# A change to a kernel

A Trainium2 kernel in Tile for eight cores. Each change is traced through the code before it is run; then its result is given, and at the end why.

## The inputs

From the reference program:

~~~python
D_MODEL = 2048
BATCH = 1
SEQ = 256
DEPTH = 1
N_META = 16
BLOCK = 128
PAD = BLOCK - N_META
EPS = 1e-6
NEG = -1e30
FOX_HEADS = 8
FOX_HEAD_DIM = D_MODEL // 16
FOX_WIDTH = FOX_HEADS * FOX_HEAD_DIM
CONV_CH = D_MODEL // 2
CONV_K = 3
GLA_HEADS = 4
GLA_DK = D_MODEL // 16
GLA_DV = D_MODEL // 8
GLA_RANK = 16
GLA_TAU = 16.0
D_FF = D_MODEL * 11 // 4
MLP_CONV_K = 3
SPLIT_SIZES = (FOX_WIDTH, FOX_WIDTH, FOX_WIDTH, FOX_HEADS,
               CONV_CH, CONV_CH, CONV_CH,
               GLA_HEADS * GLA_DK, GLA_HEADS * GLA_DK, GLA_HEADS * GLA_DV, GLA_HEADS * GLA_DV, GLA_RANK,
               D_MODEL, D_MODEL, D_MODEL)
N_IN = sum(SPLIT_SIZES)
SPLIT_POINTS = tuple(sum(SPLIT_SIZES[:i + 1]) for i in range(len(SPLIT_SIZES) - 1))
FOX_F_START = 3 * FOX_WIDTH
kernel_name = 'hybrid_fox_shortconv_gla_block'
_drawn_inputs = setup_float32
def setup_float32(seed: int = 0) -> dict:
    key = jax.random.key(0)
    ks = jax.random.split(key, 20)
    def nrm(k, shape, scale):
        return jax.random.normal(k, shape, jnp.float32) * scale
    w_in = nrm(ks[3], (DEPTH, D_MODEL, N_IN), D_MODEL ** -0.5)
    w_in = w_in.at[:, :, FOX_F_START:FOX_F_START + FOX_HEADS].multiply(0.1)
    return {
        'x': nrm(ks[0], (BATCH, SEQ, D_MODEL), 1.0),
        'meta_tokens': nrm(ks[1], (N_META, D_MODEL), 1.0),
        'norm1_g': 1.0 + nrm(ks[2], (DEPTH, D_MODEL), 0.1),
        'w_in': w_in,
        'fox_b_f': 3.0 + nrm(ks[4], (DEPTH, FOX_HEADS), 0.1),
        'gate_b': nrm(ks[5], (DEPTH, 3 * D_MODEL), 0.01),
        'conv_w': nrm(ks[6], (DEPTH, CONV_K, CONV_CH), CONV_K ** -0.5),
        'gla_w_g2': nrm(ks[7], (DEPTH, GLA_RANK, GLA_HEADS * GLA_DK), GLA_RANK ** -0.5),
        'gla_b_g': nrm(ks[8], (DEPTH, GLA_HEADS * GLA_DK), 0.1),
        'gla_norm_g': 1.0 + nrm(ks[9], (DEPTH, GLA_HEADS * GLA_DV), 0.1),
        'w_a_o': nrm(ks[10], (DEPTH, FOX_WIDTH, D_MODEL), FOX_WIDTH ** -0.5),
        'w_b_o': nrm(ks[11], (DEPTH, CONV_CH, D_MODEL), CONV_CH ** -0.5),
        'w_c_o': nrm(ks[12], (DEPTH, GLA_HEADS * GLA_DV, D_MODEL), (GLA_HEADS * GLA_DV) ** -0.5),
        'w_o': nrm(ks[13], (DEPTH, D_MODEL, D_MODEL), D_MODEL ** -0.5),
        'norm2_g': 1.0 + nrm(ks[14], (DEPTH, D_MODEL), 0.1),
        'w_up': nrm(ks[15], (DEPTH, D_MODEL, 2 * D_FF), D_MODEL ** -0.5),
        'mlp_conv_w': nrm(ks[16], (DEPTH, MLP_CONV_K, 2 * D_FF), MLP_CONV_K ** -0.5),
        'w_down': nrm(ks[17], (DEPTH, D_FF, D_MODEL), D_FF ** -0.5),
        'final_norm_g': 1.0 + nrm(ks[18], (D_MODEL,), 0.1),
    }
def setup_float32(seed=0):
    import zlib
    import numpy as np
    out = dict(_drawn_inputs(seed))
    spreads = {}
    factors = {'fox_b_f': 50.656, 'gate_b': 24.155, 'gla_b_g': 4.522}
    for name, (base, spread) in spreads.items():
        noise = np.random.default_rng([zlib.crc32(name.encode()), seed]).standard_normal(out[name].shape)
        drawn = base * np.exp(spread * noise) if base else spread * noise
        out[name] = __import__('jax').numpy.asarray(drawn.astype(out[name].dtype))
    for name, factor in factors.items():
        out[name] = (out[name] * factor).astype(out[name].dtype)
    return out
def setup_inputs():
    return {k: jnp.asarray(v).astype(jnp.bfloat16) for k, v in setup_float32(0).items()}
~~~

## The kernel

This version passes the check below.

~~~python
import numpy as np
from concourse import mybir, bass
BF = mybir.dt.bfloat16
F32 = mybir.dt.float32
ALU = mybir.AluOpType
ACT = mybir.ActivationFunctionType
AX = mybir.AxisListType
L, D, W = 272, 2048, 258
EPS = 1e-6
NEG = -1e30
QA, KA, VA, FA, SB, SC, SH, QC, KC, VC, RC, GLR, GA = (
    0, 1024, 2048, 3072, 3080, 4104, 5128, 6152, 6664, 7176, 8200, 9224, 9240)
FF = 704
TT = [(0, 128), (128, 128), (256, 16)]
SCALE = 128.0 ** -0.5
def input_shard_spec():
    C = ("core_a", "core_b", "hbm")
    return {
        "w_a_o": (None, None, C), "w_b_o": (None, None, C), "w_c_o": (None, None, C),
        "w_o": (None, None, C), "w_down": (None, None, C),
        "conv_w": (None, None, C), "norm2_g": (None, C),
        "final_norm_g": (C,),
    }
def kernel(tc, ins, outs):
    nc = tc.nc
    V, S, G, T, SP = nc.vector, nc.scalar, nc.gpsimd, nc.tensor, nc.sync
    w_in = ins["w_in"][0]
    w_up = ins["w_up"][0]
    w_down = ins["w_down"][0]
    x, meta = ins["x"][0], ins["meta_tokens"]
    fsel_np = np.zeros((64, 2), np.float32)
    for r in range(4, 8):
        for h in range(2):
            fsel_np[r * 8 + 2 * (r - 4) + h, h] = 1.0
    fsel_d = nc.inline_tensor(fsel_np)
    from contextlib import ExitStack
    with ExitStack() as st:
        cst = st.enter_context(tc.sbuf_pool(name="cst", bufs=1))
        wkp = st.enter_context(tc.sbuf_pool(name="wkp", bufs=1))
        wp = st.enter_context(tc.sbuf_pool(name="wp", bufs=1))
        gp = st.enter_context(tc.sbuf_pool(name="gp", bufs=1))
        pm = st.enter_context(tc.psum_pool(name="pm", bufs=4))
        pt = st.enter_context(tc.psum_pool(name="pt", bufs=2))
        pa = st.enter_context(tc.psum_pool(name="pa", bufs=2))
        pid = SP.partition_id()
        side = pid // 4
        pidg = G.partition_id()
        ET = mybir.EngineType
        arms = {ET.PE: T.partition_id() // 4, ET.DVE: V.partition_id() // 4,
                ET.Activation: S.partition_id() // 4, ET.Pool: pidg // 4}
        def mmps():
            return pm.tile([128, 512], F32, name="mm", tag="mm")
        def trps():
            return pt.tile([128, 1024], BF, name="tr", tag="tr")
        def atps():
            return pa.tile([128, 512], F32, name="at", tag="at")
        e1 = [gp.tile([128, 8, W], BF, name=f"e1{j}") for j in range(3)]
        HW = [130, 128]
        HO = [0, 130]
        e2 = [gp.tile([128, 8, 2, HW[i]], BF, name=f"e2{i}") for i in range(2)]
        e3 = [gp.tile([128, 8, 2, HW[i]], BF, name=f"e3{i}") for i in range(2)]
        e3s = [gp.tile([HW[i] // 2, 8, 2], F32, name=f"e3s{i}") for i in range(2)]
        e4 = [[gp.tile([128, 8, 2, 128], BF, name=f"e4{i}{j}") for j in range(3)] for i in range(2)]
        e5 = [e1[0], e1[1]]
        shared = e1 + e2 + e3 + e3s + e4[0] + e4[1]
        ident = cst.tile([128, 128], BF, name="ident")
        ones = cst.tile([128, 128], BF, name="ones")
        onesf = cst.tile([128, 128], F32, name="onesf")
        idf = cst.tile([128, 128], F32, name="idf")
        tri = cst.tile([128, 128], BF, name="tri")
        V.memset(ones[:], 1.0)
        V.memset(onesf[:], 1.0)
        G.affine_select(ident[:], ones[:], [[-1, 128]], ALU.is_equal, 0.0, 0, 1)
        G.affine_select(idf[:], onesf[:], [[-1, 128]], ALU.is_equal, 0.0, 0, 1)
        G.affine_select(tri[:], ones[:], [[1, 128]], ALU.is_ge, 0.0, 0, -1)
        chain = []
        def load(out, in_, eng=SP, depth=3):
            ins_ = eng.dma_start(out=out, in_=in_)
            if len(chain) >= depth:
                tc.add_manual_dep(
                    ins_.ins, chain[-depth].ins.name,
                    mybir.DependencyInfo(mybir.DependencyClass.Sync, mybir.DependencyReason.DATA),
                    reason="dma throttle")
            chain.append(ins_)
            return ins_
        xm = wp.tile([16, D], BF, name="xm", tag="x0")
        xa = wp.tile([128, D], BF, name="xa", tag="x1")
        xb = wp.tile([128, D], BF, name="xb", tag="x2")
        SP.dma_start(out=xm[:], in_=meta[:, :])
        SP.dma_start(out=xa[:], in_=x[0:128, :])
        SP.dma_start(out=xb[:], in_=x[128:256, :])
        p1 = cst.tile([16, 128], BF, name="p1")
        S.dma_start(out=p1[:], in_=ins["norm1_g"][0].rearrange("(k p) -> k p", p=128))
        warm = cst.tile([128, 1], F32, name="warm")
        V.memset(warm[:], 1.0)
        S.preload_act_table_set("natural_log_exp_and_others")
        S.activation(warm[:], warm[:], ACT.Ln)
        wslot = [0]
        def wtile(shape, name):
            t = wp.tile(shape, BF, name=name, tag=f"w{wslot[0] % 16}")
            wslot[0] += 1
            return t
        def wsrc(off, n, k0=0, k1=16):
            return w_in[k0 * 128:k1 * 128, bass.ds(off, n)].rearrange("(k p) c -> p k c", p=128)
        def win_head(off, name="w"):
            t = wtile([128, 16, 128], name)
            load(t[:], wsrc(off, 128))
            return t
        def win_wide(off, name):
            res = []
            for hh in range(2):
                t = wtile([128, 8, 256], name + str(hh))
                load(t[:], wsrc(off, 256, hh * 8, hh * 8 + 8))
                res.append(t)
            return res
        wsm = wp.tile([128, 16, 16], BF, name="wsm")
        SP.dma_start(out=wsm[:], in_=wsrc(side * (FA - GLR) + GLR, 16))
        wqk = [wtile([128, 8, 256], f"wqk{hh}") for hh in range(2)]
        gm = (side * 3) & pid
        for c, gbase, fbase in ((0, QC, KA), (1, KC, KA + 128)):
            off = (pid % 4) * 128 + gbase + side * (fbase - gbase) + gm * 128
            for hh in range(2):
                SP.dma_start(out=wqk[hh][:, :, c * 128:c * 128 + 128], in_=wsrc(off, 128, hh * 8, hh * 8 + 8))
        w2 = win_wide((pid % 4) * 256 + VC + side * (QA - VC), "w2")
        w3 = win_wide((pid % 4) * 256 + RC + side * (VA - RC), "w3")
        pq = cst.tile([3, 2432], BF, name="pq")
        G.memset(pq[:, 1792:2432], 0.0)
        mcw = ins["mlp_conv_w"][0]
        wg2 = cst.tile([16, 128], BF, name="wg2")
        fbt = cst.tile([8, 1], BF, name="fbt")
        fsel = cst.tile([8, 2], F32, name="fsel")
        gfin = cst.tile([128, 256], BF, name="gfin")
        xoa = wkp.tile([128, 256], BF, name="xoa")
        xob = wkp.tile([128, 256], BF, name="xob")
        xom = wkp.tile([2, 256], BF, name="xom")
        G.dma_start(out=pq[0:1, 1792:1920], in_=ins["gla_b_g"][:, bass.ds((pidg % 4) * 128, 128)])
        G.dma_start(out=wg2[:], in_=ins["gla_w_g2"][0][:, bass.ds((pidg % 4) * 128, 128)])
        G.dma_start(out=fbt[:], in_=ins["fox_b_f"][0].rearrange("(h o) -> h o", o=1))
        G.dma_start(out=fsel[:], in_=fsel_d[bass.ds(pidg * 8, 8), :])
        G.dma_start(out=pq[0:1, 1920:2176], in_=ins["gla_norm_g"][:, bass.ds((pidg % 4) * 256, 256)])
        G.dma_start(out=pq[0:3, 1408:1664],
                    in_=ins["gate_b"][0].rearrange("(g c) -> g c", g=3)[:, bass.ds(pidg * 256, 256)])
        G.dma_start(out=pq[0:3, 1664:1792], in_=ins["conv_w"][0])
        G.dma_start(out=pq[0:1, 2176:2432], in_=ins["norm2_g"][:, :])
        G.dma_start(out=pq[0:3, 0:704], in_=mcw[:, bass.ds(pidg * FF, 704)])
        G.dma_start(out=pq[0:3, 704:768], in_=mcw[:, bass.ds(pidg * FF + 5632 + 640, 64)])
        G.dma_start(out=pq[0:3, 768:1408], in_=mcw[:, bass.ds(pidg * FF + 5632, 640)])
        G.dma_start(out=gfin[:], in_=ins["final_norm_g"][:].unsqueeze(0).to_broadcast([128, 256]))
        G.dma_start(out=xoa[:], in_=x[0:128, bass.ds(pidg * 256, 256)])
        G.dma_start(out=xob[:], in_=x[128:256, bass.ds(pidg * 256, 256)])
        G.dma_start(out=xom[:], in_=meta[14:16, bass.ds(pidg * 256, 256)])
        wsc = win_head(pid * 128 + SC, name="wsc")
        wsh = win_head(pid * 128 + SH, name="wsh")
        wsb = win_head(pid * 128 + SB, name="wsb")
        wcg = win_wide(pid * 256 + GA + 4096, "wcg")
        wag = win_wide(pid * 256 + GA, "wag")
        wbg = win_wide(pid * 256 + GA + 2048, "wbg")
        wabc = []
        for nm in ("w_c_o", "w_a_o", "w_b_o"):
            t = wp.tile([128, 8, 256], BF, name=nm)
            load(t[:], ins[nm][0].rearrange("(k p) c -> p k c", p=128))
            wabc.append(t)
        wco, wao, wbo = wabc
        wo = []
        for hh in range(2):
            t = wp.tile([128, 8, 256], BF, name=f"wo{hh}")
            load(t[:], ins["w_o"][0][hh * 1024:(hh + 1) * 1024, :].rearrange("(k p) c -> p k c", p=128))
            wo.append(t)
        wup = [[None] * 6, [None] * 6]
        for kk in range(6):
            for g in range(2):
                kn = 3 if kk < 5 else 1
                t = wtile([128, kn, FF], f"wup{g}{kk}")
                for q in range(kn):
                    k0 = kk * 384 + q * 128
                    load(t[:, q, :], w_up[k0:k0 + 128, bass.ds(pid * FF + g * 5632, FF)], depth=4)
                wup[g][kk] = t
        wd = []
        wdv = w_down.rearrange("(r c) n -> r c n", r=8)
        for t_ in range(6):
            n = 128 if t_ < 5 else 64
            t = wp.tile([n, 8, 256], BF, name=f"wd{t_}", tag=(f"x{t_}" if t_ < 3 else f"w{t_ + 8}"))
            for q in range(2):
                load(t[:, 4 * q:4 * q + 4, :],
                     wdv[4 * q:4 * q + 4, t_ * 128:t_ * 128 + n, :].rearrange("r p n -> p r n"))
            wd.append(t)
        cc = st.enter_context(tc.collective(replica_groups=[list(range(8))],
                                            shared_outs=[t[:] for t in shared], sems=len(shared) + 2))
        semi = [0]
        def newsem():
            semi[0] += 1
            return cc.sems[semi[0] - 1]
        def send(dst, src, pat, sem, dt=None):
            return cc.remote_dma_broadcast_einops(dst[:] if dt is None else dst[:].bitcast(dt), src,
                                                  remote_sem=sem, repeat=pat)
        def bcast(dst, src, pat, dt=None):
            sem = newsem()
            inc = cc.remote_dma_broadcast_einops(dst[:] if dt is None else dst[:].bitcast(dt), src, remote_sem=sem, repeat=pat)
            cc.wait_inc(sem, inc, acquire=[dst[:]])
        mhalf = cst.tile([128, 4], F32, name="mhalf")
        V.memset(mhalf[:], -0.5)
        epsc = cst.tile([128, 1], F32, name="epsc")
        V.memset(epsc[:], EPS)
        xT = wkp.tile([128, 16, L], BF, name="xT")
        g1c = cst.tile([128, 16], F32, name="g1c")
        xs = [xa, xb, xm]
        wsrcs = wkp.tile([128, 512], BF, name="wsrcs")
        V.memset(wsrcs[:], 0.0)
        def warmup(n):
            ps = atps()
            for i in range(n):
                T.matmul(ps[:, 0:512], wsrcs[:, 0:128], wsrcs[:], start=True, stop=True)
        def prelude(wk):
            warmup(22)
            ss = wk.tile([128, 3], F32, name="ss")
            ssb = wk.tile([128, 3], F32, name="ssb")
            rs1 = wk.tile([128, 3], F32, name="rs1")
            ps = trps()
            T.transpose(ps[:, 0:16], p1[:], ident[:16, :16])
            V.tensor_copy(g1c[:], ps[:, 0:16])
            for i, n in ((2, 16), (0, 128), (1, 128)):
                junka = wk.tile([128, 1024], BF, name="junka", tag="junka")
                junkv = wk.tile([128, 1024], BF, name="junkv", tag="junkv")
                S.activation(junka[:n, :], xs[i][:n, 0:1024], ACT.Square, accum_out=ss[:n, i:i + 1])
                V.scalar_tensor_tensor(junkv[:n, :], xs[i][:n, 1024:2048], 1.0, xs[i][:n, 1024:2048],
                                       ALU.mult, ALU.mult, accum_out=ssb[:n, i:i + 1])
                V.tensor_tensor(ss[:n, i:i + 1], ss[:n, i:i + 1], ssb[:n, i:i + 1], ALU.add)
                S.activation(rs1[:n, i:i + 1], ss[:n, i:i + 1], ACT.Ln, bias=epsc[:n, :], scale=1.0 / D)
                S.activation(rs1[:n, i:i + 1], rs1[:n, i:i + 1], ACT.Exp, scale=-0.5)
                V.tensor_scalar(xs[i][:n, :], xs[i][:n, :], rs1[:n, i:i + 1], None, ALU.mult)
            for kt in range(16):
                ps = trps()
                for i, (n, o) in ((2, (16, 0)), (0, (128, 16)), (1, (128, 144))):
                    T.transpose(ps[:, o:o + n], xs[i][:n, kt * 128:kt * 128 + 128], ident[:n, :n])
                if kt % 2:
                    V.tensor_scalar(xT[:, kt, :], ps[:, 0:L], g1c[:, kt:kt + 1], None, ALU.mult)
                else:
                    S.activation(xT[:, kt, :], ps[:, 0:L], ACT.Copy, scale=g1c[:, kt:kt + 1])
        def proj(w, c0, m, n0=0, n1=L):
            ps = mmps()
            for kt in range(16):
                lh = w[:, kt, c0:c0 + m] if not isinstance(w, list) else w[kt // 8][:, kt % 8, c0:c0 + m]
                T.matmul(ps[:m, 0:n1 - n0], lh, xT[:, kt, n0:n1], start=(kt == 0), stop=(kt == 15))
            return ps
        pc = cst.tile([128, 19, 4], F32, name="pc")
        gbh = cst.tile([128, 2, 4], F32, name="gbh")
        def params(blocks):
            ps = trps()
            psv_ = ps[:, 0:76].rearrange("p (b k) -> p b k", k=4)
            for bl in blocks:
                T.transpose(psv_[:, bl, 0:3], pq[:, bl * 128:bl * 128 + 128], ident[:3, :3])
            b0, b1 = blocks[0], blocks[-1] + 1
            V.tensor_copy(pc[:, b0:b1, 0:3], psv_[:, b0:b1, 0:3])
        def tokmajor(wk, psv, nm):
            vt = wk.tile([128, L], BF, name=nm + "t", tag="vt", bufs=2)
            S.activation(vt[:], psv[:, 0:L], ACT.Copy)
            tr = trps()
            for i, (o, n) in enumerate(TT):
                T.transpose(tr[:n, i * 128:i * 128 + 128], vt[:, o:o + n], ident[:])
            v = wk.tile([128, 3, 128], BF, name=nm)
            V.tensor_copy(v[:, 0:2, :], tr[:, 0:256].rearrange("p (a b) -> p a b", a=2))
            V.tensor_copy(v[0:16, 2, :], tr[0:16, 256:384])
            return v
        one1 = wkp.tile([128, L], BF, name="one1")
        V.memset(one1[:], 1.0)
        fbf = wkp.tile([8, 1], F32, name="fbf")
        QT = [(14 + 86 * i, 100 + 86 * i) for i in range(3)]
        outs1 = [wkp.tile([128, W], BF, name=f"o1{h}") for h in range(2)]
        co = wkp.tile([128, W], BF, name="co")
        sem_u = [newsem(), newsem()]
        sem_c = newsem()
        incs = {}
        def logsig(z, zpos, bias, n, la, ls):
            S.activation(la, z, ACT.Abs, bias=bias)
            S.activation(la, la, ACT.Exp, scale=-1.0)
            S.activation(la, la, ACT.Ln, bias=1.0)
            V.tensor_scalar(ls, z, bias, 0.0, ALU.add, ALU.min)
        def conv_path(wk):
            params([11, 12, 13])
            V.tensor_scalar(gbh[:, :, 0:3], pc[:, 11:13, 0:3], 0.5, None, ALU.mult)
            p = proj(wsc, 0, 128)
            cs = wk.tile([128, L], BF, name="cs", tag="cs")
            S.activation(cs[:], p[:, 0:L], ACT.Copy)
            p = proj(wsh, 0, 128)
            chh = wk.tile([128, L], BF, name="chh", tag="chh")
            V.tensor_tensor(chh[:], p[:, 0:L], cs[:], ALU.mult)
            cv = wk.tile([128, W], BF, name="cv", tag="cv")
            V.tensor_scalar(cv[:], chh[:, 14:L], pc[:, 13, 2:3], None, ALU.mult)
            V.scalar_tensor_tensor(cv[:], chh[:, 13:L - 1], pc[:, 13, 1:2], cv[:], ALU.mult, ALU.add)
            V.scalar_tensor_tensor(cv[:], chh[:, 12:L - 2], pc[:, 13, 0:1], cv[:], ALU.mult, ALU.add)
            p = proj(wsb, 0, 128, 14)
            V.tensor_tensor(co[:], p[:, 0:W], cv[:], ALU.mult)
            incs["c"] = send(e1[2], co[:], "R p f -> S p R f", sem_c)
        def fox(wk):
            ps = proj(wsm, 0, 8)
            V.tensor_copy(fbf[:], fbt[:])
            la = wk.tile([8, L], F32, name="fla")
            ls = wk.tile([8, L], F32, name="fls")
            cf = wk.tile([8, L], F32, name="fcf")
            logsig(ps[0:8, 0:L], None, fbf[:], 8, la[:], ls[:])
            V.tensor_tensor(ls[:], la[:], ls[:], ALU.subtract)
            V.tensor_tensor_scan(cf[:], one1[0:8, :], ls[:], 0.0, ALU.mult, ALU.add)
            fbias = []
            for h in range(2):
                psf = atps()
                T.matmul(psf[:, 0:L], fsel[:, h:h + 1].to_broadcast([8, 128]), cf[:], start=True, stop=True)
                cfb = wk.tile([128, L], F32, name=f"cfb{h}")
                S.activation(cfb[:], psf[:, 0:L], ACT.Copy)
                row = []
                for i, (q0, n) in enumerate(QT):
                    t = wk.tile([86, n], F32, name=f"fbias{h}{i}")
                    G.affine_select(t[:], cfb[:86, 0:n], [[-1, n]], ALU.is_ge, NEG, q0, 1)
                    row.append(t)
                fbias.append(row)
            fk, fq, vf = [], [], []
            for h in range(2):
                psk = proj(wqk, 128 * h, 128)
                t = wk.tile([128, L], BF, name=f"fk{h}")
                V.tensor_copy(t[:], psk[:, 0:L])
                fk.append(t)
            for h in range(2):
                psq = proj(w2, 128 * h, 128, 14)
                t = wk.tile([128, W], BF, name=f"fq{h}")
                S.activation(t[:], psq[:, 0:W], ACT.Copy, scale=SCALE)
                fq.append(t)
            pTs = []
            for h in range(2):
                pT = [wk.tile([n, W], BF, name=f"pT{h}{i}") for i, (o, n) in enumerate(TT)]
                pTs.append(pT)
                G.memset(pT[0][64:128, 0:86], 0.0)
                G.memset(pT[1][:, 86:172], 0.0)
                for i, (q0, n) in enumerate(QT):
                    p = atps()
                    T.matmul(p[:86, 0:n], fq[h][:, i * 86:i * 86 + 86], fk[h][:, 0:n], start=True, stop=True)
                    sc = wk.tile([86, n], F32, name=f"sc{h}{i}", tag=f"sc{i}")
                    V.tensor_tensor(sc[:], p[:86, 0:n], fbias[h][i][:], ALU.add)
                    mx = wk.tile([86, 3], F32, name=f"mx{h}{i}")
                    V.tensor_reduce(mx[:, 0:1], sc[:], AX.X, ALU.max, negate=True)
                    pe = wk.tile([86, n], BF, name=f"pe{h}{i}")
                    S.activation(pe[:], sc[:], ACT.Exp, bias=mx[:, 0:1], accum_out=mx[:, 1:2])
                    V.reciprocal(mx[:, 2:3], mx[:, 1:2])
                    V.tensor_scalar(pe[:], pe[:], mx[:, 2:3], None, ALU.mult)
                    tr = trps()
                    for j, (o, m) in enumerate(TT):
                        if o >= n:
                            break
                        m = min(m, n - o)
                        T.transpose(tr[:m, j * 86:j * 86 + 86], pe[:, o:o + m], ident[:86, :86])
                        V.tensor_copy(pT[j][:m, i * 86:i * 86 + 86], tr[:m, j * 86:j * 86 + 86])
            for h in range(2):
                vf.append(tokmajor(wk, proj(w3, 128 * h, 128), f"vf{h}"))
            for h in range(2):
                pT = pTs[h]
                pso = atps()
                T.matmul(pso[:, 0:W], vf[h][:, 0, :], pT[0][:], start=True, stop=False)
                T.matmul(pso[:, 86:W], vf[h][:, 1, :], pT[1][:, 86:W], start=False, stop=False)
                T.matmul(pso[:, 172:W], vf[h][0:16, 2, :], pT[2][:, 172:W], start=False, stop=True)
                S.activation(outs1[h][:], pso[:, 0:W], ACT.Copy)
                incs[h] = send(e1[h], outs1[h][:], "R p f -> S p R f", sem_u[h])
        def gla(wk):
            kt_all = wk.tile([128, 9, L], BF, name="kt_all")
            G.memset(kt_all[:], 0.0)
            ps = proj(wsm, 0, 16)
            glr = wk.tile([16, L], BF, name="glr")
            V.tensor_copy(glr[:], ps[0:16, 0:L])
            psz = atps()
            T.matmul(psz[:, 0:L], wg2[:], glr[:], start=True, stop=True)
            params([14])
            ls = wk.tile([128, L], F32, name="ls")
            la = wk.tile([128, L], F32, name="la")
            bcum = wk.tile([128, 288], F32, name="bcum")
            V.memset(bcum[:, L:288], 0.0)
            logsig(psz[:, 0:L], None, pc[:, 14, 0:1], 128, la[:], ls[:])
            V.tensor_tensor(ls[:], ls[:], la[:], ALU.subtract)
            V.tensor_tensor_scan(bcum[:, 0:L], one1[:], ls[:], 0.0, ALU.mult, ALU.add)
            bref = wk.tile([128, 9], F32, name="bref")
            V.tensor_scalar(bref[:, 0:8], bcum[:, 0:256].rearrange("p (i j) -> p i j", j=32)[:, :, 15],
                            1.0 / 16, None, ALU.mult)
            V.tensor_scalar(bref[:, 8:9], bcum[:, 271:272], 1.0 / 16, None, ALU.mult)
            qd = wk.tile([128, 288], F32, name="qd")
            V.scalar_tensor_tensor(qd[:].rearrange("p (i j) -> p i j", j=32),
                                   bcum[:].rearrange("p (i j) -> p i j", j=32), 1.0 / 16,
                                   bref[:].unsqueeze(2).to_broadcast([128, 9, 32]), ALU.mult, ALU.subtract)
            S.activation(qd[:, 0:L], qd[:, 0:L], ACT.Exp)
            for i in range(9):
                n = min(32 * (i + 1), L)
                S.activation(kt_all[:, i, 0:n], bcum[:, 0:n], ACT.Exp, bias=bref[:, i:i + 1], scale=-1.0 / 16)
            psq = proj(wqk, 0, 128)
            psk = proj(wqk, 128, 128)
            qg = wk.tile([128, L], BF, name="qg")
            V.scalar_tensor_tensor(qg[:], psq[:, 0:L], SCALE, qd[:, 0:L], ALU.mult, ALU.mult)
            kg = wk.tile([128, L], BF, name="kg")
            V.tensor_copy(kg[:], psk[:, 0:L])
            V.tensor_tensor(kt_all[:], kt_all[:], kg[:].unsqueeze(1).to_broadcast([128, 9, L]), ALU.mult)
            att = []
            for si, (so, sn) in enumerate(TT):
                p = atps()
                a = wk.tile([sn, L - so], BF, name=f"att{si}")
                for i in range(so // 32, 9):
                    c0, c1 = 32 * i, min(32 * i + 32, L)
                    T.matmul(p[:sn, c0 - so:c1 - so], kt_all[:, i, so:so + sn], qg[:, c0:c1], start=True, stop=True)
                V.tensor_tensor(a[:, 0:sn], p[:sn, 0:sn], tri[:sn, :sn], ALU.mult)
                if L - so > sn:
                    V.tensor_copy(a[:, sn:], p[:sn, sn:L - so])
                att.append(a)
            params([15, 16])
            ogs, sqs = [], []
            for h in range(2):
                vg = tokmajor(wk, proj(w2, 128 * h, 128), f"vg{h}")
                pso = atps()
                T.matmul(pso[:, 0:W], vg[:, 0, :], att[0][:, 14:], start=True, stop=False)
                T.matmul(pso[:, 114:W], vg[:, 1, :], att[1][:], start=False, stop=False)
                T.matmul(pso[:, 242:W], vg[0:16, 2, :], att[2][:], start=False, stop=True)
                og = wk.tile([128, W], F32, name=f"og{h}")
                V.tensor_copy(og[:], pso[:, 0:W])
                osq = wk.tile([128, W], BF, name=f"osq{h}")
                S.activation(osq[:], pso[:, 0:W], ACT.Square)
                ogs.append(og)
                sqs.append(osq)
            pss = atps()
            for i in range(3):
                for h in range(2):
                    T.matmul(pss[:86, i:i + 1], sqs[h][:, i * 86:i * 86 + 86], ones[:, 0:1],
                             start=(h == 0), stop=(h == 1))
            grs = wk.tile([86, 3], F32, name="grs")
            S.activation(grs[:], pss[:86, 0:3], ACT.Ln, bias=epsc[:86, :], scale=1.0 / 256)
            S.activation(grs[:], grs[:], ACT.Exp, scale=-0.5)
            gdiag = wk.tile([86, 3, 86], F32, name="gdiag")
            V.tensor_tensor(gdiag[:], idf[:86, :86].unsqueeze(1).to_broadcast([86, 3, 86]),
                            grs[:].unsqueeze(2).to_broadcast([86, 3, 86]), ALU.mult)
            psr = atps()
            for i in range(3):
                T.matmul(psr[:, i * 86:i * 86 + 86], onesf[:86, :], gdiag[:, i, :], start=True, stop=True)
            for h in range(2):
                pr = proj(w3, 128 * h, 128, 14)
                rth = wk.tile([128, W], BF, name=f"rth{h}")
                S.activation(rth[:], pr[:, 0:W], ACT.Tanh, scale=0.5)
                rg = wk.tile([128, W], BF, name=f"rg{h}")
                V.scalar_tensor_tensor(rg[:], rth[:], 1.0, pr[:, 0:W], ALU.add, ALU.mult)
                V.tensor_scalar(rg[:], rg[:], pc[:, 15 + h, 0:1], 0.5, ALU.mult, ALU.mult)
                V.tensor_tensor(rg[:], rg[:], ogs[h][:], ALU.mult)
                V.tensor_tensor(outs1[h][:], rg[:], psr[:, 0:W], ALU.mult)
                incs[h] = send(e1[h], outs1[h][:], "R p f -> S p R f", sem_u[h])
        tg = [wkp.tile([128, 3, 2, HW[i]], BF, name=f"tg{i}") for i in range(2)]
        xo = wkp.tile([128, 2, W], F32, name="xo")
        def gates(i):
            for j, w in ((2, wcg), (0, wag), (1, wbg)):
                for t in range(2):
                    p = proj(w, t * 128, 128, 14 + HO[i], 14 + HO[i] + HW[i])
                    S.activation(tg[i][:, j, t, :], p[:, 0:HW[i]], ACT.Tanh,
                                 bias=gbh[:, t, j:j + 1], scale=0.5)
        def residual():
            tr = trps()
            trv = tr[:, 0:2 * W].rearrange("p (a f) -> p a f", a=2)
            for t in range(2):
                T.transpose(trv[:, t, 0:2], xom[:, t * 128:t * 128 + 128], ident[:2, :2])
                T.transpose(trv[:, t, 2:130], xoa[:, t * 128:t * 128 + 128], ident[:])
                T.transpose(trv[:, t, 130:258], xob[:, t * 128:t * 128 + 128], ident[:])
            V.tensor_copy(xo[:], trv)
        for arm in tc.Switch(arms, n=2):
            with tc.sbuf_pool(name=f"arm{arm}", bufs=1) as wk:
                prelude(wk)
                (gla, fox)[arm](wk)
                conv_path(wk)
                gates(0)
                residual()
        for h in range(2):
            cc.wait_inc(sem_u[h], incs[h], acquire=[e1[h][:]])
        cc.wait_inc(sem_c, incs["c"], acquire=[e1[2][:]])
        wk2 = st.enter_context(tc.sbuf_pool(name="wk2", bufs=1))
        def pairps(n):
            ps = mmps()
            return ps[:, 0:2 * n].rearrange("p (a f) -> p a f", a=2)
        def ymix(i):
            o, n = HO[i], HW[i]
            acc = wk2.tile([128, 2, n], F32, name=f"acc{i}")
            tmp = wk2.tile([128, 2, n], F32, name=f"tmp{i}", bufs=2)
            mixc = wk2.tile([128, 2, n], BF, name=f"mixc{i}")
            for j, w in ((2, wco), (0, wao), (1, wbo)):
                p = pairps(n)
                for t in range(2):
                    for r in range(8):
                        e = e1[2][:, r, o:o + n] if j == 1 else e1[r % 2][:, r // 2 + (0 if j == 2 else 4), o:o + n]
                        T.matmul(p[:, t, :], w[:, r, t * 128:t * 128 + 128], e, start=(r == 0), stop=(r == 7))
                if j == 2:
                    V.scalar_tensor_tensor(acc[:], tg[i][:, j], 1.0, p, ALU.add, ALU.mult)
                else:
                    V.scalar_tensor_tensor(tmp[:], tg[i][:, j], 1.0, p, ALU.add, ALU.mult)
                    V.tensor_tensor((mixc if j == 1 else acc)[:], acc[:], tmp[:], ALU.add)
            bcast(e2[i], mixc[:], "R p a f -> S p R a f")
        def hproj(i):
            o, n = HO[i], HW[i]
            hs = n // 2
            p = pairps(n)
            for t in range(2):
                for kt in range(16):
                    T.matmul(p[:, t, :], wo[kt // 8][:, kt % 8, t * 128:t * 128 + 128], e2[i][:, kt // 2, kt % 2, :],
                             start=(kt == 0), stop=(kt == 15))
            hf = wk2.tile([128, 2, n], F32, name=f"hf{i}")
            V.scalar_tensor_tensor(hf[:], p, 0.5, xo[:, :, o:o + n], ALU.mult, ALU.add)
            hg = wk2.tile([128, 2, n], BF, name=f"hg{i}")
            hq = wk2.tile([128, 2, n], BF, name=f"hq{i}")
            for t in range(2):
                V.tensor_scalar(hg[:, t, :], hf[:, t, :], pc[:, 17 + t, 0:1], None, ALU.mult)
            bcast(e3[i], hg[:], "R p a f -> S p R a f")
            S.activation(hq[:], hf[:], ACT.Square)
            psc = atps()
            for c in range(2):
                for t in range(2):
                    T.matmul(psc[:hs, c:c + 1], hq[:, t, c * hs:c * hs + hs], ones[:, 0:1],
                             start=(t == 0), stop=(t == 1))
            hss = wk2.tile([hs, 2], F32, name=f"hss{i}")
            V.tensor_copy(hss[:], psc[:hs, 0:2])
            bcast(e3s[i], hss[:], "R p f -> S p R f")
            S.activation(hT[:, :, o:o + n], hf[:], ACT.Copy)
            r2 = wk2.tile([hs, 2], F32, name=f"r2{i}")
            V.tensor_reduce(r2[:], e3s[i][:].rearrange("p r f -> p f r"), AX.X, ALU.add)
            V.tensor_scalar(r2[:], r2[:], 1.0 / D, EPS, ALU.mult, ALU.add)
            G.tensor_tensor(r2[:], r2[:], mhalf[:hs, 0:2], ALU.pow)
            dg = wk2.tile([hs, 2, hs], F32, name=f"dg{i}")
            V.tensor_tensor(dg[:], idf[:hs, :hs].unsqueeze(1).to_broadcast([hs, 2, hs]),
                            r2[:].unsqueeze(2).to_broadcast([hs, 2, hs]), ALU.mult)
            psb = atps()
            for c in range(2):
                T.matmul(psb[:, c * hs:c * hs + hs], onesf[:hs, :], dg[:, c, :], start=True, stop=True)
            S.activation(rs2b[:, o:o + n], psb[:, 0:n], ACT.Copy)
        wcol = lambda g, t, k: pc[:, 6 * g + t, k:k + 1]
        SLOT = {5: (0, 0), 0: (0, 1), 1: (1, 0), 2: (1, 1), 3: (2, 0), 4: (2, 1)}
        def dwconv(out, u, o, w0, w1, w2_):
            S.activation(out, u[:, o + 2:o + 130], ACT.Copy, scale=w2_)
            V.scalar_tensor_tensor(out, u[:, o + 1:o + 129], w1, out, ALU.mult, ALU.add)
            V.scalar_tensor_tensor(out, u[:, o:o + 128], w0, out, ALU.mult, ALU.add)
        def up(i, tiles):
            o, n = HO[i], HW[i]
            co_ = 128 * i
            rs = rs2b[:, o:o + n]
            for t in tiles:
                cg = wk2.tile([128, 128], BF, name="cg", tag="cg", bufs=2)
                cu = wk2.tile([128, 128], BF, name="cu", tag="cu", bufs=2)
                th = wk2.tile([128, 128], BF, name="th", tag="th", bufs=2)
                j, sl = SLOT[t]
                if t < 5:
                    p = pairps(n)
                    for g in range(2):
                        for kt in range(16):
                            T.matmul(p[:, g, :], wup[g][kt // 3][:, kt % 3, t * 128:t * 128 + 128],
                                     e3[i][:, kt // 2, kt % 2, :], start=(kt == 0), stop=(kt == 15))
                    V.tensor_tensor(u[t][:, :, o:o + n], p, rs.unsqueeze(1).to_broadcast([128, 2, n]), ALU.mult)
                    dwconv(cg[:], u[t][:, 0], co_, wcol(0, t, 0), wcol(0, t, 1), wcol(0, t, 2))
                    S.activation(th[:], cg[:], ACT.Tanh, scale=0.5)
                    dwconv(cu[:], u[t][:, 1], co_, wcol(1, t, 0), wcol(1, t, 1), wcol(1, t, 2))
                    V.scalar_tensor_tensor(cg[:], th[:], 1.0, cg[:], ALU.add, ALU.mult)
                    V.tensor_tensor(act[i][j][:, sl, :], cg[:], cu[:], ALU.mult)
                else:
                    p = mmps()
                    for kt in range(16):
                        T.matmul(p[:, 0:n], wmx[:, kt, :], e3[i][:, kt // 2, kt % 2, :], start=(kt == 0), stop=(kt == 15))
                    V.tensor_tensor(um[:, o:o + n], p[:, 0:n], rs, ALU.mult)
                    dwconv(cg[:], um, co_, pc[:, 5, 0:1], pc[:, 5, 1:2], pc[:, 5, 2:3])
                    S.activation(th[0:64, :], cg[0:64, :], ACT.Tanh, scale=0.5)
                    S.activation(cu[0:64, :], cg[64:128, :], ACT.Copy)
                    V.scalar_tensor_tensor(cg[0:64, :], th[0:64, :], 1.0, cg[0:64, :], ALU.add, ALU.mult)
                    V.tensor_tensor(act[i][j][0:64, sl, :], cg[0:64, :], cu[0:64, :], ALU.mult)
                if sl == 1:
                    bcast(e4[i][j], act[i][j][:], "R p a f -> S p R a f")
        params([17, 18])
        ymix(0)
        gates(1)
        params(list(range(11)))
        V.tensor_scalar(pc[:, 6:11, 0:3], pc[:, 6:11, 0:3], 0.5, None, ALU.mult)
        V.tensor_scalar(pc[64:128, 5, 0:3], pc[64:128, 5, 0:3], 0.5, None, ALU.mult)
        hT = wk2.tile([128, 2, W], BF, name="hT")
        rs2b = wk2.tile([128, W], F32, name="rs2b")
        hproj(0)
        ymix(1)
        u = [wk2.tile([128, 2, W], BF, name=f"u{t}") for t in range(5)]
        um = wk2.tile([128, W], BF, name="um")
        wmx = wp.tile([128, 16, 128], BF, name="wmx", tag="w14")
        for kk in range(6):
            for g in range(2):
                kn = 3 if kk < 5 else 1
                G.tensor_copy(wmx[:, 3 * kk:3 * kk + kn, 64 * g:64 * g + 64], wup[g][kk][:, :, 640:704])
        act = [[wk2.tile([128, 2, 128], BF, name=f"act{i}{j}") for j in range(3)] for i in range(2)]
        for i in range(2):
            G.memset(act[i][0][:, 0, :], 0.0)
        up(0, (5, 0, 1))
        hproj(1)
        up(0, (2, 3, 4))
        up(1, (5, 0, 1, 2, 3, 4))
        for i in range(2):
            p = mmps()
            first = True
            for t in (5, 0, 1, 2, 3, 4):
                j, sl = SLOT[t]
                m = 64 if t == 5 else 128
                for r in range(8):
                    T.matmul(p[:, 0:256], e4[i][j][:m, r, sl, :], wd[t][:m, r, :], start=first, stop=False)
                    first = False
            for t in range(2):
                T.matmul(p[:, t * 128:t * 128 + 128], hT[:, t, 2 + 128 * i:130 + 128 * i], ident[:],
                         start=False, stop=(t == 1))
            ybf = wk2.tile([128, 129], F32, name=f"yb{i}")
            yb = ybf[:].bitcast(BF)
            junk = wk2.tile([128, 256], BF, name=f"jk{i}")
            S.activation(junk[:], p[:, 0:256], ACT.Square, accum_out=ybf[:, 128:129])
            V.tensor_tensor(yb[:, 0:256], p[:, 0:256], gfin[:], ALU.mult)
            bcast(e5[i], ybf[:], "R p f -> S p R f", F32)
            fs = wk2.tile([128, 2], F32, name=f"fs{i}")
            V.tensor_reduce(fs[:, 0:1], e5[i][:, :, 256:258].bitcast(F32).rearrange("p r o -> p o r"), AX.X, ALU.add)
            V.tensor_scalar(fs[:, 0:1], fs[:, 0:1], 1.0 / D, EPS, ALU.mult, ALU.add)
            G.tensor_tensor(fs[:, 1:2], fs[:, 0:1], mhalf[:, 0:1], ALU.pow)
            ob = wk2.tile([128, 8, 256], BF, name=f"ob{i}", tag="ob")
            V.tensor_scalar(ob[:, 0:4, :], e5[i][:, 0:4, 0:256], fs[:, 1:2], None, ALU.mult)
            S.activation(ob[:, 4:8, :], e5[i][:, 4:8, 0:256], ACT.Copy, scale=fs[:, 1:2])
            for q in range(2):
                SP.dma_start(out=outs[0][0][i * 128:i * 128 + 128, q * 1024:q * 1024 + 1024],
                             in_=ob[:, 4 * q:4 * q + 4, :].rearrange("p r f -> p (r f)"))
~~~

## The check

Each version is built for the chip and then run in the instruction-level simulator with its race detector on. The run must end, and the outputs must be finite and agree with the reference within bounds. A version can fail by a data race, a semaphore race, a deadlock, NaN or inf, wrong values, a read of memory that it has not written, or a refusal by the build. The simulator fills memory that was never written with NaN and refuses most reads of bytes that still belong to an earlier tile. Tile gives a tile its slot at its first write; tiles of one tag take their slots in the order in which the code first writes them, while other ready work may be reordered; a deadlock over slots is found when the kernel is built.

## Change 1, to the kernel above

~~~diff
--- before.py
+++ after.py
@@ -113,8 +113,9 @@
                 load(t[:], wsrc(off, 256, hh * 8, hh * 8 + 8))
                 res.append(t)
             return res
-        wsm = wp.tile([128, 16, 16], BF, name="wsm")
-        SP.dma_start(out=wsm[:], in_=wsrc(side * (FA - GLR) + GLR, 16))
+        wsm = wp.tile([128, 16, 72], BF, name="wsm")
+        V.memset(wsm[:, :, 16:72], 0.0)
+        SP.dma_start(out=wsm[:, :, 0:16], in_=wsrc(side * (FA - GLR) + GLR, 16))
         wqk = [wtile([128, 8, 256], f"wqk{hh}") for hh in range(2)]
         gm = (side * 3) & pid
         for c, gbase, fbase in ((0, QC, KA), (1, KC, KA + 128)):
@@ -228,14 +229,20 @@
                 S.activation(rs1[:n, i:i + 1], ss[:n, i:i + 1], ACT.Ln, bias=epsc[:n, :], scale=1.0 / D)
                 S.activation(rs1[:n, i:i + 1], rs1[:n, i:i + 1], ACT.Exp, scale=-0.5)
                 V.tensor_scalar(xs[i][:n, :], xs[i][:n, :], rs1[:n, i:i + 1], None, ALU.mult)
+                if i == 2:
+                    ps = trps()
+                    for kt in range(16):
+                        T.transpose(ps[:, kt * 16:kt * 16 + 16], xm[:, kt * 128:kt * 128 + 128], ident[:16, :16])
+                    V.tensor_tensor(xT[:, :, 0:16], ps[:, 0:256].rearrange("p (k t) -> p k t", k=16),
+                                    g1c[:].unsqueeze(2).to_broadcast([128, 16, 16]), ALU.mult)
             for kt in range(16):
                 ps = trps()
-                for i, (n, o) in ((2, (16, 0)), (0, (128, 16)), (1, (128, 144))):
-                    T.transpose(ps[:, o:o + n], xs[i][:n, kt * 128:kt * 128 + 128], ident[:n, :n])
+                for i in range(2):
+                    T.transpose(ps[:, i * 128:i * 128 + 128], xs[i][:, kt * 128:kt * 128 + 128], ident[:])
                 if kt % 2:
-                    V.tensor_scalar(xT[:, kt, :], ps[:, 0:L], g1c[:, kt:kt + 1], None, ALU.mult)
+                    V.tensor_scalar(xT[:, kt, 16:L], ps[:, 0:256], g1c[:, kt:kt + 1], None, ALU.mult)
                 else:
-                    S.activation(xT[:, kt, :], ps[:, 0:L], ACT.Copy, scale=g1c[:, kt:kt + 1])
+                    S.activation(xT[:, kt, 16:L], ps[:, 0:256], ACT.Copy, scale=g1c[:, kt:kt + 1])
         def proj(w, c0, m, n0=0, n1=L):
             ps = mmps()
             for kt in range(16):
@@ -292,7 +299,7 @@
             V.tensor_tensor(co[:], p[:, 0:W], cv[:], ALU.mult)
             incs["c"] = send(e1[2], co[:], "R p f -> S p R f", sem_c)
         def fox(wk):
-            ps = proj(wsm, 0, 8)
+            ps = proj(wsm, 0, 72)
             V.tensor_copy(fbf[:], fbt[:])
             la = wk.tile([8, L], F32, name="fla")
             ls = wk.tile([8, L], F32, name="fls")
@@ -360,7 +367,7 @@
         def gla(wk):
             kt_all = wk.tile([128, 9, L], BF, name="kt_all")
             G.memset(kt_all[:], 0.0)
-            ps = proj(wsm, 0, 16)
+            ps = proj(wsm, 0, 72)
             glr = wk.tile([16, L], BF, name="glr")
             V.tensor_copy(glr[:], ps[0:16, 0:L])
             psz = atps()
@@ -423,8 +430,8 @@
                     T.matmul(pss[:86, i:i + 1], sqs[h][:, i * 86:i * 86 + 86], ones[:, 0:1],
                              start=(h == 0), stop=(h == 1))
             grs = wk.tile([86, 3], F32, name="grs")
-            S.activation(grs[:], pss[:86, 0:3], ACT.Ln, bias=epsc[:86, :], scale=1.0 / 256)
-            S.activation(grs[:], grs[:], ACT.Exp, scale=-0.5)
+            V.tensor_scalar(grs[:], pss[:86, 0:3], 1.0 / 256, EPS, ALU.mult, ALU.add)
+            G.tensor_tensor(grs[:], grs[:], mhalf[:86, 0:3], ALU.pow)
             gdiag = wk.tile([86, 3, 86], F32, name="gdiag")
             V.tensor_tensor(gdiag[:], idf[:86, :86].unsqueeze(1).to_broadcast([86, 3, 86]),
                             grs[:].unsqueeze(2).to_broadcast([86, 3, 86]), ALU.mult)
~~~

### Trace

1. The diff, hunk by hunk.
 - `wsm` grows from `[128, 16, 16]` to `[128, 16, 72]` BF in pool `wp`; `V.memset(wsm[:, :, 16:72], 0.0)` is new; the DMA now writes `wsm[:, :, 0:16]`.
 - `prelude`: after row block i == 2, a new `ps = trps()` takes 16 transposes of `xm`, then `V.tensor_tensor` writes `xT[:, :, 0:16]`. The kt loop keeps two transposes per step at columns 0 and 128, and writes `xT[:, kt, 16:L]`.
 - `fox` and `gla`: `proj(wsm, 0, 8)` and `proj(wsm, 0, 16)` become `proj(wsm, 0, 72)`; output PSUM `ps[:72, 0:272]`.
 - `gla`: `grs` by `V.tensor_scalar` from PSUM, then `G.tensor_tensor` with `ALU.pow` and `mhalf[:86, 0:3]`.

2. Space for `wsm`. Old bytes per partition: 16·16·2 = 512. New: 16·72·2 = 2304. Growth is 1792 bytes. Is the total near the limit? Main sums, in bytes.
 - `gp`: e1 3·8·258·2 = 12384; e2 8·2·130·2 + 8·2·128·2 = 4160+4096 = 8256; e3 8256; e3s 128; e4 6·4096 = 24576. Sum 53600.
 - `wp`: x0..x2 at 4096 each = 12288 (wd tiles 8·256·2 = 4096 fit). Tags w0..w15: win_head and win_wide tiles 4096 each; wup tiles 3·704·2 = 4224.
 - Slots in order: wqk w0,w1; w2 w2,w3; w3 w4,w5; wsc,wsh,wsb w6..w8; wcg w9,w10; wag w11,w12; wbg w13,w14; wup starts at w15 and wraps to w0..w10. All but w9..w14 have 4224 (the kk=5 tiles, on w9 and w10, are small). So about 16·4224 = 67584 at most. wabc 3·4096, wo 2·4096: 20480. wsm 2304. Sum about 102656.
 - `cst`: ident, ones, tri 768; onesf, idf 1024; p1 256; pq 4864; wg2 256; gfin 512; pc 304; gbh 32; small ones. About 8.3 KiB with padding.
 - `wkp`: xoa, xob, xom 1536; xT 8704; wsrcs 1024; one1 544; outs1 1032; co 516; tg 3·2·258·2 = 3096; xo 2064. About 18.6 KB.
 - Running total about 53600+102656+8300+18600 = 183156. Usable, by the Trainium skill's SBUF page, is about 208 KiB = 212992. Remaining about 29800 for the arm pool.

3. Does the arm pool fit? `gla`: junka, junkv 4096; kt_all 9·272·2 = 4896; glr 544; ls, la 2176; bcum 1152; qd 1152; qg, kg 1088; att 544+288+32 = 864; vt 2·544 = 1088; vg 2·768 = 1536; og 2·1032 = 2064; osq 1032; gdiag 1032; rth, rg 2064; conv 544+544+516 = 1604; small. Sum about 26.6 KB.
 - `fox`: junk 4096; fla, fls, fcf 3264; cfb 2176; fbias per head (100+186+272)·4 = 2232, two heads 4464; fk 1088; fq 1032; pT 2·3·516 = 3096; sc 2232; pe 2·(200+372+544) = 2232; vt 1088; vf 1536; conv 1604; small 300. Sum about 28.2 KB.
 - The margin looks like about 1.6 KB, within 5 KiB, so bytes are needed for the outer pools.

4. Finer sum. w-tags: w15 and w0..w10 receive twelve wup tiles in the order kk, g: kk=5 tiles land on w9 and w10, so those stay at 4096; w15, w0..w8 are ten slots at 4224 = 42240; w9..w14 six at 4096 = 24576. wd_3..5 (4096) use w11..w13; wmx 4096 uses w14. Sum 66816. wp total: 12288+66816+20480+2304 = 101888.
 - cst: 256·3 + 512·2 + 256 + 4 (warm) + 4864 + 256 + 2 + 8 + 512 + 16 + 4 + 64 + 304 + 32 = 8114; with 32-byte rounding about 8250.
 - wkp: 512·3 + 8704 + 1024 + 544 + 4 + 1032 + 516 + 3096 + 2064 = 18520; rounded about 18700.
 - gp 53600, taken as about 53800. Outer total 182638 to 182900. Left 212992 − 182800 = about 30190.
 - fox in bytes: junka 2048, junkv 2048, ss/ssb/rs1 96, fla..fcf 3·1088 = 3264, cfb 2176, fbias 4464, fk 1088, fq 1032, pT 3096, sc 2232, mx 6·32 = 192, pe 2232, vt 1088, vf 1536, cs/chh/cv 1604: 28196, padded about 28500.
 - About 1.7 KB remains. This closes in favour of fitting, though the exact capacity the allocator uses is not printed. wk2 later: acc 2064, tmp two bufs of two names 4128, mixc 1032, hf 2064, hg, hq 2064, dg about 1032, hT 1032, rs2b 1032, u 5160, um 516, cg/cu/th 1536, act 3072, yb 1032, jk 1024, ob 4096: about 31 KB.

5. That sum exceeds 30.2 KB, so it is redone. tmp0: [128,2,130] F32 = 1040, bufs=2 gives 2080; tmp1 2048; acc 1040+1024; mixc 520+512; hf 2064; hg 1032; hq 1032; dg 2·65·4 + 2·64·4 = 520+512; hss, r2 128 padded; hT 1032; rs2b 1032; u 5·1032 = 5160; um 516; cg, cu, th 6·256 = 1536; act 6·512 = 3072; ybf 2·516 = 1032; jk 1024; fs 64. ob: two names, tag "ob", one slot 4096.
 - Sum: 4128+2064+1032+2064+1032+1032+1032+128+1032+1032+5160+516+1536+3072+1032+1024+64+4096 = 32076.
 - Against about 30190 it overshoots by about 1.9 KB; before the change it would have had 31980 and overshot by about 0.1 KB, yet that version builds. So the true capacity exceeds the figure used: "≈208 KiB" is approximate or the 16 KiB scratch is smaller. The old margin is unknown, and 1792 bytes may or may not be in it. The question stays open as a risk of H.

6. Who writes `wsm`? Memset covers 16..71, DMA 0..15, disjoint and complete. The DMA destination has 32-byte runs as sub-rows. All 72 lhsT columns are defined. Output 72 partitions from partition 0, 272 fp32 = 1088 bytes, one bank. Readers take `ps[0:8]` and `ps[0:16]`: unchanged values. 

7. New transposes: `ps` BF `[128,1024]`, 2048 bytes, one bank; columns kt·16, last 240..255. Input `xm[:, 128 cols]` is 16 partitions, identity 16×16, output [128,16]. `xs[2]` is `xm`, already scaled by `rs1`. View `(k t)` with k=16 matches; `g1c` broadcast [128,16,16]. `g1c` is written before the loop. One PSUM input, one SBUF input: legal. Pairs are even and 4-byte aligned, as the PSUM page requires of 2-byte transposes.

8. kt loop: i=0 at 0, i=1 at 128, reading `ps[:, 0:256]` into `xT[:, kt, 16:272]`; width 256 matches. Token order meta, x0, x1 is kept. `ps` name reuse is local; pt has two slots released after the copies.

9. `grs`: `V.tensor_scalar(…, 1.0/256, EPS, mult, add)` on PSUM [86,3], F32 SBUF output. Does GpSimd touch PSUM? No: `grs` and `mhalf` are SBUF. `mhalf` is [128,4], filled with -0.5 before the arms. (mean+EPS)^-0.5 equals the old exp(-0.5 ln). Same pow form as in `hproj`. `epsc` remains used in prelude. Pool is one engine of `arms`, so G work within the Switch is covered.

10. Forecast. The algebra, indices, writers and orders close. The riskiest new access is the zero columns of `wsm`, closed by `V.memset(wsm[:, :, 16:72], 0.0)`. What is left is the 1792-byte growth against a budget that cannot be pinned down. A pass is expected, with a build refusal for space as the main alternative.

Verdict before the run: it passes the check (chance of passing: 77 in 100).

### Result

The version was refused by the build.

~~~text
ValueError: Not enough space for pool "wk2" with 30.75 kb per partition, max_allocated=0 in MemoryType.SB. There was 29.71875 kb per partition left
Pool allocated at kernel.py:532
~~~

## Trying a fix

The build needs 30.75 KiB per partition for `wk2` and finds 29.71875 left, so it is 1056 bytes short. Step 5 left this growth open. The line `wsm = wp.tile([128, 16, 72], BF, name="wsm")` takes 2304 bytes where 512 were taken. `wp` stays open beside `wk2`, so 1792 bytes are lost. Without them 31.46875 KiB would be left, a margin of 736 bytes. A repair has to supply at least 1056 bytes while keeping the 72 columns. In `ymix`, `tmp0` and `tmp1` have separate tags with two slots each, although VectorE alone writes and reads them for a short time. One tag for both removes two slots of 2·128·4 = 1024 bytes and delays no weight load.

~~~diff
--- before.py
+++ after.py
@@ -482,5 +482,5 @@
             o, n = HO[i], HW[i]
             acc = wk2.tile([128, 2, n], F32, name=f"acc{i}")
-            tmp = wk2.tile([128, 2, n], F32, name=f"tmp{i}", bufs=2)
+            tmp = wk2.tile([128, 2, n], F32, name=f"tmp{i}", tag="tmp", bufs=2)
             mixc = wk2.tile([128, 2, n], BF, name=f"mixc{i}")
             for j, w in ((2, wco), (0, wao), (1, wbo)):
~~~

`wk2` falls by 2048 bytes to 28.75 KiB, which leaves 0.96875 KiB of the 29.71875. The shared slots take the larger width, 130. Each call uses one `tmp` tile, written and read twice by VectorE, so the slot of `tmp0` is free for `tmp1` without a cycle. The main remaining risk is a fault in the new `xT`, `wsm` or `grs` code that the build refusal hid; their indices and writers close on reading. Chance of passing: 91 in 100.

The patched version passed the check.

The run confirms that the shared tag gives `wk2` enough room and that the new `wsm`, `xT` and `grs` code together meets the bounds; it tested none of those hunks alone, and nothing was run on a chip. The patch cures the shortage. All 72 columns stay. It gives up two of the four `tmp` slots, and neither was needed: `ymix` makes one `tmp` tile per call and is called twice, so each of the two old tags had a slot more than its one tile could use. The try spoke of the slot of `tmp0` coming free for `tmp1`, but the shared tag still has two slots for the two tiles, so `tmp1` need not wait for that slot.

## Why change 1 failed

The rule comes from the message: a pool must fit in what the pools still open leave. `wp` is still open when `wk2` is entered, so any widening of `wsm` comes straight out of that room. The arm pool is not involved, since its `with` block has closed by then. Before the change only the spare 736 bytes protected the same `wk2` tiles, and no line of the kernel reserved them.

On a chip. The build refuses this version, so no program exists and nothing reaches a chip.

The trace in hindsight. Step 4 named the right pool and put it at "about 31 KB", which is right; step 5 then added it wrongly. Its own terms, 4128+2064+1032+2064 through 64+4096, come to 31076 bytes, not the 32076 it wrote. The extra 1000 made the passing kernel seem to overshoot, and step 5 concluded that "the true capacity exceeds the figure used", so the sum was set aside.

With 31076 the figures agree with both builds. Against its estimate of 30190 left, the changed version is short by 886 bytes. With 1792 given back, 31982 is left and the old version fits by 906. The build's own figures put the need 412 bytes higher, and the room 242 bytes higher, than these sums; neither alters the sign.

The step's "31980" for the version before the change is the room, 30190 plus 1792, and is sound; the need of 32076 set against it is the false figure, and so is the conclusion that "The old margin is unknown". Step 10 then forecast a pass on an unclosed count. The outer pools were counted closely enough in steps 2 to 4, and the patched version passed, so the code of the later steps hid no second fault that this check finds.

To carry over. When a change widens a tile in a pool that stays open, add the later pool's tiles twice and compare the old and new totals; if the sum says that the passing kernel does not fit, look for an error in the addition before doubting the capacity.
